# A change to a kernel

A Trainium2 kernel in raw Bass. Each change is traced through the code before it is run; then its result is given, and at the end why.

## The inputs

From the reference program:

~~~python
D_MODEL = 1024
BATCH = 1
SEQ = 256
DEPTH = 1
DEC_BATCH = 8
DEC_SEQ = 1
PAST_LEN = 2048
PAGE_SIZE = 128
HG_HEADS = 8
HG_KEY = 128
HG_VAL = D_MODEL // HG_HEADS
HG_KW = HG_HEADS * HG_KEY
HG_VW = HG_HEADS * HG_VAL
HG_CHUNK = 32
POOL_WINDOWS = (2, 4, 8, 16)
POOL_GROUPS = 4
POOL_W = D_MODEL
POOL_GW = POOL_W // POOL_GROUPS
POOL_BUF = 15
N_EXPERTS = 32
TOP_K = 4
D_FF = D_MODEL
SWIGLU_LIMIT = 7.0
SWIGLU_ALPHA = 1.702
MOE_BLOCK = 128
PLE_DIM = 256
EPS = 1e-6
IN_COLS = 2 * HG_KW + 2 * HG_VW + POOL_W + 2 * D_MODEL
kernel_name = "hgrn2_pool_gated_moe_ple_step"
_drawn_inputs = setup_inputs
def setup_inputs(seed: int = 0) -> dict:
    key = jax.random.key(seed)
    ks = iter(jax.random.split(key, 32))
    def nrm(shape, scale):
        return scale * jax.random.normal(next(ks), shape, jnp.float32)
    def gain(shape):
        return 1.0 + nrm(shape, 0.05)
    return {
        "x_prompt": nrm((BATCH, SEQ, D_MODEL), 1.0),
        "x_sample": nrm((DEC_BATCH, DEC_SEQ, D_MODEL), 1.0),
        "p_prompt": nrm((DEPTH, BATCH, SEQ, PLE_DIM), 1.0),
        "p_sample": nrm((DEPTH, DEC_BATCH, DEC_SEQ, PLE_DIM), 1.0),
        "state_hgrn": nrm((DEPTH, DEC_BATCH, HG_HEADS, HG_KEY, HG_VAL), 0.5),
        "state_pool": nrm((DEPTH, DEC_BATCH, POOL_BUF, POOL_W), 1.0),
        "g_mix": gain((DEPTH, D_MODEL)),
        "w_in": nrm((DEPTH, D_MODEL, IN_COLS), D_MODEL ** -0.5),
        "hg_lb_logits": nrm((DEPTH + 1, HG_KW), 0.1),
        "hg_norm": gain((DEPTH, HG_VAL)),
        "w_pool": nrm((DEPTH, POOL_GROUPS, POOL_GW, POOL_GW), POOL_GW ** -0.5),
        "pool_scale": gain((DEPTH, POOL_W)),
        "w_out": nrm((DEPTH, D_MODEL, D_MODEL), D_MODEL ** -0.5),
        "g_ffn": gain((DEPTH, D_MODEL)),
        "w_router": nrm((DEPTH, D_MODEL, N_EXPERTS), D_MODEL ** -0.5),
        "b_router": nrm((DEPTH, N_EXPERTS), 0.01),
        "w_gate": nrm((DEPTH, N_EXPERTS, D_MODEL, D_FF), D_MODEL ** -0.5),
        "b_gate": nrm((DEPTH, N_EXPERTS, D_FF), 0.01),
        "w_up": nrm((DEPTH, N_EXPERTS, D_MODEL, D_FF), D_MODEL ** -0.5),
        "b_up": nrm((DEPTH, N_EXPERTS, D_FF), 0.01),
        "w_down": nrm((DEPTH, N_EXPERTS, D_FF, D_MODEL), D_FF ** -0.5),
        "b_down": nrm((DEPTH, N_EXPERTS, D_MODEL), 0.01),
        "g_ple": gain((DEPTH, D_MODEL)),
        "w_ple_gate": nrm((DEPTH, D_MODEL, D_MODEL), D_MODEL ** -0.5),
        "w_ple_proj": nrm((DEPTH, PLE_DIM, D_MODEL), PLE_DIM ** -0.5),
        "g_final": gain((D_MODEL,)),
    }
def setup_inputs(seed=0):
    import zlib
    import numpy as np
    out = dict(_drawn_inputs(seed))
    spreads = {}
    factors = {'b_gate': 8.0, 'b_up': 8.0, 'b_down': 8.0, 'g_ple': 7.31}
    for name, (base, spread) in spreads.items():
        noise = np.random.default_rng([zlib.crc32(name.encode()), seed]).standard_normal(out[name].shape)
        drawn = base * np.exp(spread * noise) if base else spread * noise
        out[name] = __import__('jax').numpy.asarray(drawn.astype(out[name].dtype))
    for name, factor in factors.items():
        out[name] = (out[name] * factor).astype(out[name].dtype)
    return out
~~~

## The kernel

This version passes the check below. Parts that the changes do not touch are left out, as marked.

~~~python
from contextlib import ExitStack
import numpy as np
import concourse.bass as bass
from concourse import mybir
F32 = mybir.dt.float32
I32 = mybir.dt.int32
U32 = mybir.dt.uint32
ALU = mybir.AluOpType
ACT = mybir.ActivationFunctionType
AX_X = mybir.AxisListType.X
P = 128
D = 1024
SEQ = 256
NS = 8
T = SEQ + NS
TS = (P, P, NS)
NT = len(TS)
ORD = (2, 0, 1)
KD = D // P
H = 8
CH = 32
NCH = SEQ // CH
WINDOWS = (2, 4, 8, 16)
BUF = 15
NE = 32
TOPK = 4
CAP = 64
NBLK = -(-T // CAP)
NTAB = NBLK * NE + 2
LIMIT = 7.0
ALPHA = 1.702
EPS = 1e-6
FAR = 4096.0
HALF = 512
PLE = 256
GRAN = 2048
NGRAN = 3 * D * D // (P * GRAN)
# ... lines 38 to 43 stand in the diff
            ("u", 4096), ("u", 4608), ("gb", 6144), ("gb", 6656)]
NSLOT = 4
def bank_jobs():
    jobs = []
    def chunk(kind, n, pair, drains):
        for t in range(2):
            jobs.append(((kind, n, t), 2 * pair + t, drains[t]))
    jobs += [(("hT", 0, 0), 0, "a"), (("lb",), 7, "v"), (("hT", 0, 1), 1, "v")]
    jobs += [(("hT", 1, 0), 2, "a"), (("hT", 1, 1), 3, "v"), (("hT", 2, 0), 4, "v")]
    for kind, drain in (("q", "v"), ("f", "a")):
        for h in range(H):
            jobs.append(((kind, h), h % 4, drain))
    jobs.append((("gf",), 5, "v"))
    chunk("v", 0, 0, "av")
    jobs += [(("v", "s", j), 4, "v") for j in range(4)]
    chunk("v", 1, 1, "av")
    jobs.append((("os",), 7, "v"))
    jobs += [(("gT", c), c % 4, "v") for c in range(KD)]
    jobs += [(("gaT", c), c % 4, "a") for c in range(4)]
    for n in range(4):
        jobs.append((("score", n // 2, n % 2), 5 + n % 3, "v"))
    for n in range(4):
        jobs.append((("kT", n // 2, n % 2), 5 + (n + 1) % 3, "a"))
    jobs += [(("gaT", c), c % 4, "a") for c in range(4, KD)]
    for n in range(4):
        jobs += [(("dS", n // 2, n % 2, c), 4 + c, "v") for c in range(4)]
        jobs += [(("uT", c), c % 4, "a") for c in (2 * n, 2 * n + 1)]
    jobs += [(("o", t, half), 4 + 2 * t + half, "v") for t in range(2) for half in range(2)]
    jobs += [(("gbT", c), c % 3, "a") for c in range(4)]
# ... lines 73 to 82 left out
    jobs += [(("rank",), 4, "v"), (("wT",), 5, "a")]
# ... lines 84 to 92 left out
def build(nc, x_prompt, x_sample, p_prompt, p_sample, state_hgrn, state_pool, g_mix, w_in,
# ... lines 94 to 99 left out
    drain_count, before = {}, {}
    seen, last = {"a": 0, "v": 0}, {}
    for name, bank, e in jobs:
        seen[e] += 1
        drain_count[name] = seen[e]
        before[name] = last.get(bank)
        last[bank] = name
    with ExitStack() as ctx:
# ... lines 108 to 110 left out
        bank = [ctx.enter_context(nc.psum_tensor(f"bank{n}", [P, HALF], F32)) for n in range(8)]
        at = [0]
# ... lines 113 to 116 left out
        def view(start, floats, rows=P):
            return arena[0:rows, start:start + floats]
# ... lines 119 to 122 left out
        V = take(3 * D)
# ... lines 124 to 132 left out
        BAND = take(4 * (144 + P))
# ... lines 134 to 154 left out
        FS = take(64)
# ... lines 156 to 182 left out
        sums = [view(BAND, 544).rearrange("p (k t) -> p k t", k=2),
                view(G0 + KD * (T + 16), 544).rearrange("p (k t) -> p k t", k=2)]
# ... lines 185 to 201 left out
        bias_dd = view(V + HALF, HALF)
        xT_e = view(G12, D)
        y_sb = sig_sb = view(G12 + D, D)
        g_sb = actT = view(TMP, D)
        u_sb = act_sb = view(G0, D)
        comb = view(BAND, T)
# ... lines 208 to 218 left out
        small.at = 0
# ... lines 220 to 224 left out
        wT = view(FS, T)
# ... lines 226 to 358 left out
        def _(sp):
# ... lines 360 to 377 left out
            def load_experts(i, e, split=False):
                for at_ in range(2 * NGRAN * PER - (2 if split else 0)):
# ... lines 380 to 416 left out
            for at_ in range(19, 2 * NGRAN * PER):
# ... lines 418 to 421 left out
            with sp.Fori(1, PAIRS // PER - 1) as q:
                load_experts(PER * q, 2 * PER * q)
            load_experts(PAIRS - PER, NE - 2 * PER, split=True)
            for j in range(2):
                for one in range(2):
                    at_ = 2 * NGRAN * PER - 2 + one
                    sp.wait_ge(s_used, 2 * NGRAN * (PAIRS - PER) + at_ + 3)
                    done = s_gr[at_ % RING] if j else s_half[one]
                    sp.dma_start(gran[at_ % RING][:, j, :], source(at_, NE - 2 * PER)[:, j, :]).then_inc(done, 16)
# ... lines 431 to 433 left out
            with sp.If(more > 0):
                with sp.Fori(1, NBLK) as b:
                    with sp.Fori(0, PAIRS // PER) as q:
                        load_experts(b * PAIRS + PER * q, 2 * PER * q)
# ... lines 438 to 440 left out
        def _(pool):
# ... lines 442 to 507 left out
            for r in range(4):
                rows = slice(r * NE, (r + 1) * NE)
                pool.dma_start(bias_gu[rows], (b_gate, b_up)[r // 2][0][:, halves(r % 2)]).then_inc(ld["bias"], 16)
                pool.dma_start(bias_dd[rows], b_down[0][:, halves(r % 2)]).then_inc(ld["bdown"], 16)
# ... lines 512 to 514 left out
            for r in range(4):
                rows = slice(r * NE, (r + 1) * NE)
                step(pool.tensor_copy(esel[rows].rearrange("p (e c) -> p e c", e=2),
                                      ident[rows, r * NE:r * NE + 2].unsqueeze(2).to_broadcast([NE, 2, CAP])))
            for r in range(4):
                rows = slice(r * NE, (r + 1) * NE)
                step(pool.tensor_copy(eis[rows, 0:NBLK * NE].rearrange("p (b e) -> p b e", e=NE),
                                      ident[rows, rows].unsqueeze(1).to_broadcast([NE, NBLK, NE])))
            pool.memset(eis[:, NBLK * NE:NTAB], 0.0).then_inc(s_esel, 1)
            def finish(r1):
# ... lines 525 to 529 left out
                for t, first, n, parts_ in ((0, 12, 1, 2), (2, 14, 3, 1), (1, 16, 4, 3)):
                    s = stat[lanes(t), first:first + 1]
                    pool.wait_ge(s_sqf, 6 * r1 + n)
                    step(pool.tensor_scalar(s, s, EPS, None, ALU.add))
                    for c in range(1, parts_):
                        more_ = stat[lanes(t), first + c:first + c + 1]
# ... lines 536 to 544 left out
        def _(pe):
# ... lines 546 to 796 left out
            def every_other(k):
                first = 2 * P * (k // 2) + k % 2
                return slice(first, first + 2 * P - 1, 2)
# ... lines 800 to 839 left out
            keep_warm(1, bank[5])
            begin(("rank",))
            pe.wait_ge(s_rt, 1)
            def rank(t, lhs, rows, s, start, stop):
                return pe.matmul(bank[4][rows, t * NE:(t + 1) * NE], lhs, msk[lanes(s), s, :], start=start, stop=stop,
                                 skip_group_check=True)
            def count(s, start, stop):
                return pe.matmul(bank[4][0:8, 3 * NE:4 * NE], ones[lanes(s), 0:8], msk[lanes(s), s, :], start=start,
                                 stop=stop, skip_group_check=True)
            rank(0, before_t, slice(0, P), 0, True, True)
            rank(1, ones, slice(0, P), 0, False, False)
            rank(2, ones, slice(0, P), 0, False, False)
            for c in (0, 32):
                rank(2, before_t[0:NS, 0:NS], slice(c, c + NS), 2, False, False)
            count(0, False, False)
            count(2, False, False)
            keep_warm(1, bank[5])
            pe.wait_ge(s_rt, 2)
            rank(1, before_t, slice(0, P), 1, False, True)
            rank(2, ones, slice(0, P), 1, False, True)
            fill_done(count(1, False, True), ("rank",))
            keep_warm(2, bank[5])
            def turn_weights():
                pe.wait_ge(s_rt, 4)
                begin(("wT",))
                for t in range(NT):
                    for r in range(4):
                        ins = pe.matmul(bank[5][r * NE:(r + 1) * NE, toks(t)], wdn[lanes(t), t, :],
                                        ident[lanes(t), lanes(t)], start=True, stop=True, tile_position=(0, r * NE))
# ... lines 869 to 875 stand in the diff
                    pe.matmul(bank[2 + k % 4][:, toks(t)], x[lanes(t), t, k * P:(k + 1) * P], ident[lanes(t), lanes(t)],
                              start=(t == 0), stop=False, skip_group_check=True)
            def turn_embeddings():
                pe.wait_ge(ld["ptok"], 32)
                for k in range(2):
                    begin(("pT", k))
                    for t in range(NT):
                        ins = pe.transpose(job_bank(("pT", k))[:, toks(t)], ptok[lanes(t), t, k * P:(k + 1) * P],
                                           ident[lanes(t), lanes(t)])
                    fill_done(ins, ("pT", k))
            GATE, UP, AT, XG, Y, CT = bank[0:2], bank[2:4], bank[4:6], bank[6:8], bank[0:2], bank[7]
            def hp(one):
                return slice(CAP * one, CAP * one + CAP)
            def gather(ks, signal=None):
                for k in ks:
                    for t in range(2):
                        ins = pe.matmul(XG[k // 4][:, (k % 4) * P:(k % 4 + 1) * P], h2[:, t, every_other(k)], oh[:, t, :],
                                        start=(k % 4 == 0 and t == 0), stop=False, skip_group_check=True)
                        if signal and k % 4 == 0 and t == 0:
                            ins.then_inc(signal, 1)
            def gather_samples(halves_=range(2)):
                for k in range(4):
                    for c in halves_:
                        rows = slice(32 * c, 32 * c + NS)
                        ins = pe.matmul(XG[c][:, k * P:(k + 1) * P], h2[rows, 2, every_other(4 * c + k)], oh[rows, 2, :],
                                        start=False, stop=True, skip_group_check=True, tile_position=(32 * c, 0))
                        if k == 3:
                            ins.then_inc(s_xg, 1)
            def turn_half(out, src, c, signal=None):
                for j in range(4):
                    k = 4 * c + j
                    ins = pe.transpose(out[c][:, j * P:(j + 1) * P], src[:, every_other(k)], ident)
                    if signal and k == 0:
                        ins.then_inc(signal, 1)
                return ins
            def project(t, n):
                name = ("pp", t, n)
                begin(name)
                for k in range(2):
                    for j in ((n,) if t < 2 else range(4)):
                        ins = pe.matmul(piece(("pp", t, j)), pT[k][:, toks(t)], wproj[:, k, cols(t, j)],
# ... lines 917 to 923 stand in the diff
                        at_ = 2 * NGRAN * n + 8 * m + 2 * g + one
                        if isinstance(i0, int) and i0 == 0 and at_ in early:
                            pe.wait_ge(s_early[at_], 16)
                            yield early[at_]
                        elif isinstance(i0, int) and i0 == 0:
                            place = place_of(at_)
                            pe.wait_ge(s_gr[place], 16 if at_ <= 16 else 16 * ((at_ - 19) // RING + 2))
                            yield gran[place]
                        else:
                            pe.wait_ge(s_gr[at_ % RING], i0 * (16 * 2 * NGRAN // RING) + 16 * ((at_ - 19) // RING + 2))
                            yield gran[at_ % RING]
                def products(m, out, src, first, steps=range(4)):
                    for g in steps:
                        if m == 2 and g % 2 == 0:
                            pe.wait_ge(s_aTs, 2 * i + g // 2 + 1)
                        if opening and m == 0 and g == 2:
                            gather(range(4, KD))
                            gather_samples((1,))
                            keep_warm(2, bank[5])
                        if m == 0 and g == 2:
# ... lines 944 to 950 stand in the diff
                            pe.wait_ge(s_mixed, 8 * (i + 1))
                            project(2, 0)
                        if project_tiles and m == 1:
                            for half in ((), (0,), (1, 2), (3,))[g]:
                                project(half // 2, half % 2)
                        halved = last and (m, g) == (2, 3)
                        if halved:
                            w = [gran[(2 * NGRAN * PER - 2 + one) % RING] for one in range(2)]
                            for one in range(2):
                                pe.wait_ge(s_half[one], 16)
                        else:
                            w = list(granules(m, g))
                        for j in range(2):
                            if halved and j == 1:
                                w = list(granules(m, g))
                            k = 2 * g + j
                            for c in range(2):
                                if halved and j == 1 and c == 1:
                                    ins.then_inc(s_yh, 1)
                                for one in range(2):
                                    ins = pe.matmul(out[c][hp(one), :],
                                                    src[:, k * P + CAP * one:k * P + CAP * one + CAP],
                                                    w[one][:, j, halves(c)], start=(first and k == 0),
                                                    stop=(k == KD - 1))
                                    if m == 1 and k == 0 and c == 0 and one == 0:
                                        ins.then_inc(s_used, 1)
                                    if j == 1 and c == 1 and not (g == 3 and one == 1):
                                        ins.then_inc(s_used, 1)
                    return ins
                def biases(rs, n_esel):
                    pe.wait_ge(s_esel, n_esel)
                    for r in rs:
                        rows = slice(r * NE, (r + 1) * NE)
                        pe.matmul((GATE + UP)[r][:, :], esel[rows], bias_gu[rows], start=True, stop=False,
                                  tile_position=(r * NE, 0))
                def next_gate_steps():
                    biases(range(2), i + 2)
                    for g in range(3):
                        if g != 1:
                            pe.wait_ge(s_xe, 2 * i + 3 + g // 2)
                        w = list(granules(0, g, n + 1))
                        for j in range(2):
                            k = 2 * g + j
                            for c in range(2):
                                for one in range(2):
                                    ins = pe.matmul(GATE[c][hp(one), :],
                                                    xT_e[:, k * P + CAP * one:k * P + CAP * one + CAP],
                                                    w[one][:, j, halves(c)], start=False, stop=False)
                                    if j == 1 and c == 1:
                                        ins.then_inc(s_used, 1)
                if opening:
                    for name in (("lg", 0), ("lg", 1), ("xq", 0, 0), ("x1", 1, 0)):
                        wait_drained(pe, name)
                    pe.wait_ge(ld["bias"], 64)
                    biases(range(4), i + 1)
                    pe.wait_ge(s_xe, 1)
                elif alone:
                    pe.wait_ge(s_xe, 2 * i + 1)
                    pe.wait_ge(s_mixed, 8 * (i + 1))
                    biases(range(4), i + 1)
                products(0, GATE, xT_e, False, range(0 if opening or alone else 3, 4)).then_inc(s_gate, 1)
                if not (opening or alone):
                    pe.wait_ge(s_mixed, 8 * (i + 1))
                    biases(range(2, 4), i + 1)
                products(1, UP, xT_e, False).then_inc(s_up, 1)
# ... lines 1016 to 1022 stand in the diff
                    gather_samples((0,))
                pe.wait_ge(s_actr, i + 1)
                pe.wait_ge(s_mixed, 8 * (i + 1))
                if project_tiles:
                    wait_drained(pe, ("pp", 1, 1))
                for c in range(2):
                    turn_half(AT, act_sb, c, s_used if last else None).then_inc(s_aT, 1)
                pe.wait_ge(s_ohw, i + 1)
                for t in range(NT):
                    ins = pe.transpose(CT[:, toks(t)], ohw[lanes(t), t, :], ident[lanes(t), lanes(t)])
                ins.then_inc(s_cT, 1)
                products(2, Y, actT, True).then_inc(s_y, 1)
                pe.wait_ge(s_c, i + 1)
                if not last:
                    gather(range(4, KD), s_used)
                    gather_samples((1,))
# ... lines 1039 to 1049 stand in the diff
                    mix(range(4), (2, 3, 4, 5, 6, 7, 0, 1))
                    pe.wait_ge(s_ys, 2 * i + 2)
                    mix(range(4, KD), (2, 3, 4, 5, 6, 7, 0, 1))
                    finish("")
                else:
                    pe.wait_ge(s_ys, 2 * i + 2)
                    if not alone:
                        next_gate_steps()
# ... lines 1058 to 1064 stand in the diff
                        pe.wait_ge(s_mixed, 8 * (i + 1) + k - 3)
                        mix((k,), (2, 3, 4, 5, 2, 3, 4, 5))
            def finish(r):
                blocks = NBLK if r else 1
                def turn_back(t):
                    pe.wait_ge(s_mixed, 8 * (blocks * PAIRS + 1))
                    for half in range(2):
                        name = ("xr" + r, t, half)
                        begin(name)
                        for j in range(4):
                            ins = pe.transpose(job_bank(name)[lanes(t), j * P:(j + 1) * P], xt[:, 4 * half + j, toks(t)], ident)
                        fill_done(ins, name)
                def gate(t, half):
                    name = ("pg" + r, t, half)
                    begin(name)
                    for k in range(KD):
                        for n in ((half,) if t < 2 else range(4)):
                            ins = pe.matmul(gate_piece(r, t, n), xT[:, k, toks(t)], gran[k // 2][:, k % 2, gate_cols(t, n)],
                                            start=(k == 0), stop=(k == KD - 1))
                            if k == KD - 1:
                                fill_done(ins, ("pg" + r, t, n))
                def first_gate(ks):
                    for k in ks:
                        if k % 2 == 0:
                            pe.wait_ge(s_ple[k // 2], 32 if r else 16)
                        pe.wait_ge(s_xTk, (KD if r else 0) + k + 1)
                        if k == 0:
                            pe.wait_ge(s_mixed, 8 * (NBLK * PAIRS + 1) if r else 8 * PAIRS + 2)
                        for half in range(2):
                            name = ("pg" + r, 0, half)
                            if k == 0:
                                begin(name)
                            ins = pe.matmul(gate_piece(r, 0, half), xT[:, k, toks(0)],
                                            gran[k // 2][:, k % 2, gate_cols(0, half)],
                                            start=(k == 0), stop=(k == KD - 1))
                            if k == KD - 1:
                                fill_done(ins, name)
                first_gate(range(4))
                turn_back(0)
                first_gate(range(4, 6))
                turn_back(2)
                turn_back(1)
                first_gate(range(6, KD))
                gate(2, 0)
                gate(1, 0)
                gate(1, 1)
                gate(1, 2)
            pe.wait_ge(s_oh, 1)
            pe.wait_ge(s_h2s, 1)
            pe.wait_ge(s_h2l, 1)
            for t in range(2):
                wait_drained(pe, ("xq", 1, t))
# ... lines 1117 to 1124 stand in the diff
            pair(PAIRS - PER, 1, last=True)
            more = pe.value_load(flag)
            with pe.If(more > 0):
                pe.wait_ge(s_out, 64)
                pe.wait_ge(s_oh, PAIRS + 1)
                gather(range(KD))
                gather_samples()
                with pe.Fori(1, NBLK) as b:
                    with pe.Fori(0, PAIRS // PER) as q:
                        for n in range(PER):
                            pair(b * PAIRS + PER * q, n, alone=True)
                pe.wait_ge(s_xe, 2 * NBLK * PAIRS + 2)
                finish("2")
        @block.scalar
        def _(act):
            def copy_out(name, dst, src):
                wait_filled(act, name)
                drain_done(act.activation(dst, src, ACT.Copy), name)
            def turned(tag, dst, tiles=range(NT)):
                for t in tiles:
                    for half in range(2 if t < 2 else 1):
                        name = (tag, t, half)
                        if drainer[name] == "a":
                            turned_bank(name, dst, copy_out)
            chain = [0]
            def rms(s, n, done, lane=0):
                act.wait_ge(s_act, chain[0])
                act.activation(s, s, ACT.Sqrt, bias=eps[lane:lane + s.shape[0]], scale=1.0 / n).then_inc(done, 1)
            def sum_squares(src, dst, s):
# ... lines 1154 to 1270 left out
            rms(stat[32:32 + NS, 16:24], P, s_osq, 32)
            def pool_gate(blocks):
                for c in blocks:
                    name = ("gbT", c)
                    wait_filled(act, name)
                    drain_done(act.activation(gbT[:, c, :], job_bank(name)[:, 0:T], ACT.Sigmoid), name)
            pool_gate(range(4))
            for half in range(2):
                name = ("ur", half)
                copy_out(name, urows[:, halves(half)], job_bank(name)[0:BUF + NS, :])
            pool_gate(range(4, KD))
            squares(lambda t: h2[:, t, :], 1, (2, 0))
            act.wait_ge(s_rows, 4)
            act.activation(h2[32:32 + NS, 2, :], h2[0:NS, 2, :], ACT.Copy).then_inc(s_h2s, 1)
            squares(lambda t: h2[:, t, :], 1, (1,))
            act.wait_ge(s_rinv, 1)
            act.activation(h2[:, 1, :], x[:, 1, :], ACT.Copy, scale=stat[:, 5:6]).then_inc(s_h2l, 1)
            act.activation(stat[:, 31:32], eps, ACT.Exp)
            act.wait_ge(s_rt, 3)
            act.activation(exw, exw, ACT.Exp).then_inc(s_rta, 1)
            def rows_in(i, c):
                act.wait_ge(s_xg, 2 * i + c + 1)
                for k in range(4 * c, 4 * c + 4):
                    ins = act.activation(xT_e[:, k * P:(k + 1) * P], bank[6 + c][:, (k % 4) * P:(k % 4 + 1) * P], ACT.Copy,
                                         scale=gffn[:, k:k + 1])
                ins.then_inc(s_xe, 1)
            def projected(t, n):
                name = ("pp", t, n)
                copy_out(name, pps[t][lanes(t), cols(t, n)], piece(name))
            def times_gain(pairs, done):
# ... lines 1301 to 1312 stand in the diff
                    for n in range(4):
                        projected(2, n)
                    for t in range(2):
                        for n in range(2):
                            projected(t, n)
                if last:
                    times_gain(PAIRS - 1, s_xTg)
                if not last:
                    rows_in(i + 1, 0)
                act.wait_ge(s_cT, i + 1)
                act.activation(comb, bank[7][:, 0:T], ACT.Copy).then_inc(s_c, 1)
                if last:
                    act.wait_ge(s_yh, 1)
                    act.activation(y_sb[:, halves(0)], bank[0][:, :], ACT.Copy).then_inc(s_yhs, 1)
                else:
                    act.wait_ge(s_y, i + 1)
                    act.activation(y_sb[:, halves(0)], bank[0][:, :], ACT.Copy).then_inc(s_ys, 1)
                    rows_in(i + 1, 1)
            def finish(r):
                first = 3 if r else 0
                def sum_x(t):
                    wait_drained(act, ("xr" + r, t, 1))
                    if t != ORD[1]:
                        act.wait_ge(s_sq3, first + (0, 2, 1)[t])
                    act.activation(sq[lanes(t)], xo[lanes(t), t, :], ACT.Square, scale=1.0 / 32,
                                   accum_out=stat[lanes(t), 8 + t:9 + t]).then_inc(s_sq3, 1)
                def gated(t, n):
                    name, c = ("pg" + r, t, n), (32 * n if t == 2 else 0)
                    wait_filled(act, name)
# ... lines 1342 to 1344 left out
                def sum_final(t, n, c):
                    w = gate_cols(t, n) if t < 2 else slice(0, D)
                    nth = 6 * (1 if r else 0) + (0, 3, 2)[t] + n
                    act.wait_ge(s_xfin, nth + 1)
                    if (t, n) == (0, 0):
                        act.wait_ge(s_sq3, first + 3)
                    else:
                        act.wait_ge(s_sqf, nth)
                    act.activation(sq[lanes(t), w], xo[lanes(t), t, w], ACT.Square, scale=1.0 / 32,
                                   accum_out=stat[lanes(t), c:c + 1]).then_inc(s_sqf, 1)
                if r:
                    times_gain(NBLK * PAIRS, s_xTk)
                for t in (0, 2, 1):
                    sum_x(t)
                gated(0, 0)
                gated(0, 1)
                for n in range(4):
                    gated(2, n)
                for n in range(2):
                    sum_final(0, n, 12 + n)
                sum_final(2, 0, 14)
                gated(1, 0)
                sum_final(1, 0, 16)
                gated(1, 1)
                sum_final(1, 1, 17)
                gated(1, 2)
                sum_final(1, 2, 18)
                act.wait_ge(s_fin, 3 * (1 if r else 0) + 3)
                act.wait_ge(s_xog, (1 if r else 0) + 1)
# ... lines 1374 to 1381 stand in the diff
            finish("")
            more = act.value_load(flag)
            with act.If(more > 0):
                act.wait_ge(s_out, 64)
                rows_in(PAIRS, 0)
                rows_in(PAIRS, 1)
                with act.Fori(1, NBLK) as b:
                    with act.Fori(0, PAIRS) as e:
                        pair(b * PAIRS + e)
                finish("2")
        @block.vector
        def _(dve):
            chain = [0]
            def step(ins):
                chain[0] += 1
                ins.then_inc(s_dve, 1)
                dve.wait_ge(s_dve, chain[0])
            def copy_out(name, dst, src):
                wait_filled(dve, name)
                drain_done(dve.tensor_copy(dst, src), name)
            def turned(tag, dst, tiles=range(NT)):
                for t in tiles:
                    for half in range(2 if t < 2 else 1):
                        name = (tag, t, half)
                        if drainer[name] == "v":
                            turned_bank(name, dst, copy_out)
            dve.wait_ge(s_const, 1)
            dve.wait_ge(s_x[2], 16)
            step(dve.tensor_tensor(htok[0:NS, 2, :], x[0:NS, 2, :], x[0:NS, 2, :], ALU.mult))
# ... lines 1411 to 1611 left out
            def by_expert(rows):
                return rows.rearrange("p t (e c) -> p t e c", e=2)
# ... lines 1614 to 1649 left out
            def logits(c, t):
                rows = slice(c, c + TS[t])
                return dve.scalar_tensor_tensor(lg[rows, t, :], job_bank(("lg", t % 2))[rows, t * NE:(t + 1) * NE],
                                                stat[rows, 4 + t:5 + t], br_b[rows], ALU.mult, ALU.add)
# ... lines 1654 to 1674 left out
            dve.tensor_tensor(exw, top[:, :, 0:TOPK], top[:, :, 0:1].to_broadcast([P, NT, TOPK]), ALU.subtract)\
               .then_inc(s_rt, 1)
            one_hot = [P, NT, TOPK, NE]
            dve.wait_ge(s_rt, 2)
            dve.memset(slot_tab[:, :, NBLK * NE:NTAB], 0.0)
            wait_filled(dve, ("rank",))
            def slots_of(b):
                return dve.scalar_tensor_tensor(slot_tab[:, :, b * NE:(b + 1) * NE],
                                                bank[4][:, 0:NT * NE].rearrange("p (t e) -> p t e", t=NT),
                                                FAR - CAP * b, msk, ALU.add, ALU.mult)
            step(slots_of(0))
            select_tokens(0)
            dve.wait_ge(s_rta, 1)
            step(dve.tensor_reduce(ssum, exw, AX_X, ALU.add))
            step(dve.reciprocal(rsum, ssum))
            step(dve.tensor_tensor(exw, exw, rsum.to_broadcast([P, NT, TOPK]), ALU.mult))
            step(dve.tensor_tensor(hit, hit, exw.unsqueeze(3).to_broadcast(one_hot), ALU.mult))
            dve.tensor_reduce(wdn, hit.rearrange("p t k e -> p t e k"), AX_X, ALU.add).then_inc(s_rt, 1)
            def first_rows_in(c):
                dve.wait_ge(s_xg, c + 1)
                dve.tensor_tensor(xT_e[:, halves(c)].rearrange("p (k c) -> p k c", k=4),
                                  bank[6 + c][:, :].rearrange("p (k c) -> p k c", k=4),
                                  gffn[:, 4 * c:4 * c + 4].unsqueeze(2).to_broadcast([P, 4, P]), ALU.mult).then_inc(s_xe, 1)
            first_rows_in(0)
            for b in range(1, NBLK):
                slots_of(b)
            step(dve.tensor_reduce(stat[0:8, 16:17], bank[4][0:8, 3 * NE:4 * NE], AX_X, ALU.max))
            drain_done(dve.tensor_scalar(flag, stat[0:1, 16:17], CAP + 0.5, None, ALU.is_gt), ("rank",))
            dve.memset(wt_tab[:, :, NBLK * NE:NTAB], 0.0)
# ... lines 1704 to 1710 stand in the diff
                weigh_tokens(i)
                dve.wait_ge(s_ohw, i + 1)
                if not last:
                    select_tokens(i + 1)
                dve.wait_ge(s_gate, i + 1)
                for c in range(2):
                    ins = dve.tensor_scalar(g_sb[:, halves(c)], bank[c][:, :], LIMIT, None, ALU.min)
                ins.then_inc(s_gclip, 1)
                dve.wait_ge(s_gsig, i + 1)
                dve.tensor_tensor(g_sb, g_sb, sig_sb, ALU.mult).then_inc(s_dloop, 1)
                if first:
                    wait_drained(dve, ("wT",))
                    dve.memset(stat[:, 20:21], 0.0).then_inc(s_mixed, 8)
                    dve.wait_ge(s_esel, 1)
                dve.wait_ge(s_up, i + 1)
                for c in range(2):
                    ins = dve.tensor_scalar(u_sb[:, halves(c)], bank[2 + c][:, :], LIMIT, -LIMIT, ALU.min, ALU.max)
                ins.then_inc(s_uclip, 1)
                if not last:
                    select_experts(i + 1)
                dve.wait_ge(s_dloop, i + 1)
                dve.wait_ge(s_uclip, i + 1)
                dve.scalar_tensor_tensor(act_sb, u_sb, 1.0, g_sb, ALU.add, ALU.mult).then_inc(s_actr, 1)
                for c in range(2):
                    dve.wait_ge(s_aT, 2 * i + c + 1)
                    dve.tensor_copy(actT[:, halves(c)], bank[4 + c][:, :]).then_inc(s_aTs, 1)
                dve.wait_ge(s_y, i + 1)
                dve.tensor_copy(y_sb[:, halves(1)], bank[1][:, :]).then_inc(s_ys, 2 if last else 1)
                if last:
# ... lines 1740 to 1747 left out
                else:
                    for k in range(KD):
                        src = bank[2 + k % 4][:, 0:T]
                        dve.wait_ge(s_mix, 8 * i + k + 1)
                        if first:
# ... lines 1753 to 1757 left out
            def finish(r):
# ... lines 1759 to 1762 left out
                        wait_filled(dve, name)
                        drain_done(dve.tensor_copy(xo[lanes(t), t, halves(half)], job_bank(name)[lanes(t), :]), name)
                def final(t, w, n):
                    wait_drained(dve, ("pg" + r, t, n))
                    o = pgs[lanes(t), t, w]
                    step(dve.tensor_tensor(o, pps[t][lanes(t), w], o, ALU.mult))
                    dve.tensor_tensor(xo[lanes(t), t, w], xo[lanes(t), t, w], o, ALU.add).then_inc(s_xfin, 1)
                def scale(t, w, c):
                    dve.wait_ge(s_fin, 3 * r1 + (1, 3, 2)[t])
                    b = stat[lanes(t), c:c + 1]
                    dve.scalar_tensor_tensor(yout[lanes(t), t, w], xo[lanes(t), t, w], b, gfin_b[lanes(t), w],
                                             ALU.mult, ALU.mult).then_inc(s_yout, 1)
                for t in (0, 2, 1):
                    rows_of_x(t)
                dve.wait_ge(s_r3, 4 * r1 + 3)
                for c in range(1, 4):
                    ins = dve.tensor_copy(stat[32 * c:32 * c + NS, 10:11], stat[0:NS, 10:11])
                ins.then_inc(s_r3, 1)
                dve.wait_ge(ld["gfin"], 32 if r else 16)
                final(0, halves(0), 0)
                final(0, halves(1), 1)
                final(2, slice(0, D), 3)
                scale(0, slice(0, D), 13)
                scale(2, slice(0, D), 14)
                final(1, halves(0), 0)
                dve.wait_ge(s_xfin, 6 * r1 + 4)
                dve.tensor_tensor(pgs[:, 1, halves(0)], xo[:, 1, halves(0)], gfin_b[:, halves(0)], ALU.mult)\
                   .then_inc(s_xog, 1)
                final(1, gate_cols(1, 1), 1)
# ... lines 1792 to 1799 stand in the diff
            with dve.If(more > 0):
                dve.wait_ge(s_out, 64)
                select_tokens(PAIRS)
                select_experts(PAIRS)
                with dve.Fori(1, NBLK) as b:
                    with dve.Fori(0, PAIRS) as e:
                        pair(b * PAIRS + e)
                finish("2")
_INS = ["x_prompt", "x_sample", "p_prompt", "p_sample", "state_hgrn", "state_pool", "g_mix", "w_in",
        "hg_lb_logits", "hg_norm", "w_pool", "pool_scale", "w_out", "g_ffn", "w_router", "b_router", "w_gate",
        "b_gate", "w_up", "b_up", "w_down", "b_down", "g_ple", "w_ple_gate", "w_ple_proj", "g_final"]
_OUTS = [(1, SEQ, D), (NS, 1, D), (1, 1, H, P, P), (1, 1, BUF, D), (1, NS, H, P, P), (1, NS, BUF, D)]
def kernel(**inputs):
    import concourse.bacc as _bacc
    from concourse.bass_utils import run_bass_kernel_spmd as _run
    nc = _bacc.Bacc("TRN2", target_bir_lowering=False, num_devices=1)
    arrays, args = {}, []
    for name in _INS:
        a = np.ascontiguousarray(inputs[name])
        arrays[f"in_{name}_dram"] = a
        args.append(nc.dram_tensor(f"in_{name}_dram", a.shape, mybir.dt.from_np(a.dtype), kind="ExternalInput").ap())
    for i, shape in enumerate(_OUTS):
        args.append(nc.dram_tensor(f"out_{i}_dram", shape, F32, kind="ExternalOutput").ap())
    build(nc, *args)
    r = _run(nc, [arrays], core_ids=[0])
    return tuple(r.results[0][f"out_{i}_dram"] for i in range(len(_OUTS)))
~~~

## The check

Each version is built for the chip and then run in the instruction-level simulator with its race detector on. The run must end, and the outputs must be finite and agree with the reference within bounds. A version can fail by a data race, a semaphore race, a deadlock, NaN or inf, wrong values, a read of memory that it has not written, or a refusal by the build. The simulator fills memory that was never written with NaN and refuses most reads of bytes that still belong to an earlier tile. The race detector takes semaphore waits and drains, with what follows from them, as order. Queue order serves between TensorE's matmuls and transposes, except in the row-tile case below; on another engine it does not order a compute instruction's write after an earlier compute instruction's read, whatever the distance. It also counts as data races, when nothing orders them, two engines on one PSUM bank and 32-partition quadrant, reads included; two matmuls from different row tiles of one tiling mode into one bank and quadrant; and two Pool instructions in which different Q7 cores both read or both write the same 16 partitions, the cores being counted from each operand's start partition. A wait on an engine's compute instruction covers its earlier compute instructions. Most reads of SBUF or PSUM bytes last written under another tensor's name are refused, padding included.

## Change 1, to the kernel above

~~~diff
--- before.py
+++ after.py
@@ -38,6 +38,7 @@
 RING = 16
 PAIRS = NE // 2
 PER = 2
+LATE = 10
 assert PER * 2 * NGRAN % RING == 0 and PAIRS % (2 * PER) == 0
 W_CHUNKS = [("q", 0), ("q", 512), ("f", 1024), ("f", 1536), ("v", 2048), ("v", 2560),
             ("g", 3072), ("g", 3584), ("ga", 5120), ("ga", 5632),
@@ -869,7 +870,7 @@
                 fill_done(ins, ("wT",))
             def down_bias(k):
                 rows = slice(k // 4 * NE, (k // 4 + 1) * NE)
-                pe.matmul(bank[2 + k % 4][:, 0:T], bias_dd[rows, (k % 4) * P:(k % 4 + 1) * P], wT[rows, :], start=True,
+                pe.matmul(bank[2 + k % 4][:, 0:T], bias_dd[rows, (k % 4) * P:(k % 4 + 1) * P], wT[rows, :], start=False,
                           stop=False, skip_group_check=True, tile_position=(rows.start, 0))
             def turn_x1(k):
                 for t in range(NT):
@@ -917,7 +918,7 @@
                                         start=(k == 0), stop=(k == 1))
                         if k == 1:
                             fill_done(ins, ("pp", t, j))
-            def pair(i0, n, opening=False, second=False, last=False, project_tiles=False, alone=False):
+            def pair(i0, n, opening=False, late=False, last=False, project_tiles=False, alone=False):
                 i = i0 + n
                 def granules(m, g, n=n):
                     for one in range(2):
@@ -944,7 +945,7 @@
                             pe.wait_ge(s_xe, 2 * i + 2)
                         if opening and m == 1 and g == 0:
                             turn_weights()
-                        if second and m == 1 and g == 3:
+                        if late and m == 1 and g == 3:
                             turn_embeddings()
                         if project_tiles and m == 1 and g == 0:
                             pe.wait_ge(ld["wproj"], 16)
@@ -1016,7 +1017,7 @@
                 if project_tiles:
                     wait_drained(pe, ("pp", 2, 3))
                 if not last:
-                    if second:
+                    if late:
                         wait_drained(pe, ("pT", 1))
                     pe.wait_ge(s_oh, i + 2)
                     gather(range(4), s_used)
@@ -1039,11 +1040,10 @@
                 def mix(ks, banks):
                     for k in ks:
                         out = bank[banks[k]][:, 0:T]
-                        if opening:
+                        if late:
                             turn_x1(k)
-                        if second:
                             down_bias(k)
-                        pe.matmul(out, y_sb[:, k * P:(k + 1) * P], comb, start=not (opening or second), stop=True,
+                        pe.matmul(out, y_sb[:, k * P:(k + 1) * P], comb, start=not late, stop=True,
                                   skip_group_check=True).then_inc(s_mix, 1)
                 if last:
                     pe.wait_ge(s_yhs, 1)
@@ -1058,7 +1058,7 @@
                     if opening:
                         for name in (("wT",), ("rank",)):
                             wait_drained(pe, name)
-                    if second:
+                    if late:
                         pe.wait_ge(ld["bdown"], 64)
                     mix(range(4), (2, 3, 4, 5))
                     for k in range(4, KD):
@@ -1117,8 +1117,13 @@
             gather(range(4))
             gather_samples((0,))
             pair(0, 0, opening=True)
-            pair(0, 1, second=True)
-            with pe.Fori(1, PAIRS // PER - 1) as q:
+            pair(0, 1)
+            with pe.Fori(1, LATE // PER) as q:
+                for n in range(PER):
+                    pair(PER * q, n)
+            pair(LATE, 0)
+            pair(LATE, 1, late=True)
+            with pe.Fori(LATE // PER + 1, PAIRS // PER - 1) as q:
                 for n in range(PER):
                     pair(PER * q, n)
             pair(PAIRS - PER, 0, project_tiles=True)
@@ -1301,12 +1306,12 @@
                 act.wait_ge(s_mixed, 8 * (pairs + 1))
                 for k in range(KD):
                     act.activation(xT[:, k, :], xt[:, k, :], ACT.Copy, scale=gple[:, k:k + 1]).then_inc(done, 1)
-            def pair(i, first=False, second=False, last=False, project_tiles=False):
+            def pair(i, first=False, late=False, last=False, project_tiles=False):
                 if first:
                     copy_out(("wT",), wT, bank[5][:, 0:T])
                 act.wait_ge(s_gclip, i + 1)
                 act.activation(sig_sb, g_sb, ACT.Sigmoid, scale=ALPHA).then_inc(s_gsig, 1)
-                if second:
+                if late:
                     for k in range(2):
                         copy_out(("pT", k), pT[k], job_bank(("pT", k))[:, 0:T])
                 if project_tiles:
@@ -1374,8 +1379,10 @@
                 act.activation(yout[:, 1, halves(0)], pgs[:, 1, halves(0)], ACT.Copy,
                                scale=stat[:, 18:19]).then_inc(s_yout_a, 1)
             pair(0, first=True)
-            pair(1, second=True)
-            with act.Fori(2, PAIRS - PER) as i:
+            with act.Fori(1, LATE + 1) as i:
+                pair(i)
+            pair(LATE + 1, late=True)
+            with act.Fori(LATE + 2, PAIRS - PER) as i:
                 pair(i)
             pair(PAIRS - PER, project_tiles=True)
             pair(PAIRS - 1, last=True)
@@ -1704,7 +1711,7 @@
             dve.wait_ge(s_rt, 4)
             step(dve.tensor_copy(wt_tab[:, :, 0:NBLK * NE].rearrange("p t (b e) -> p t b e", e=NE),
                                  wdn.unsqueeze(2).to_broadcast([P, NT, NBLK, NE])))
-            def pair(i, first=False, second=False, last=False):
+            def pair(i, first=False, last=False):
                 if first:
                     first_rows_in(1)
                 dve.wait_ge(s_xg, 2 * i + 2)
@@ -1792,8 +1799,7 @@
                 final(1, gate_cols(1, 2), 2)
                 scale(1, halves(1), 18)
             pair(0, first=True)
-            pair(1, second=True)
-            with dve.Fori(2, PAIRS - 1) as i:
+            with dve.Fori(1, PAIRS - 1) as i:
                 pair(i)
             pair(PAIRS - 1, last=True)
             more = dve.value_load(flag)
~~~

### Trace

1. The hunks, in diff order.
- `LATE = 10`: a new constant.
- `down_bias`: `start=True` becomes `start=False`; banks 2-5, `bias_dd`, `wT`.
- `pair` on PE: `second` is renamed `late`; `turn_embeddings` (the `pT` jobs) and the `("pT", 1)` drain wait follow it.
- `mix`: `turn_x1` and `down_bias` both run under `late`, into one bank; the product's flag is `start=not late`.
- `ld["bdown"]` is awaited under `late`.
- PE pair list: pair 1 is plain, a loop, pairs 10 and 11 (`late`), a loop.
- ACT: the rename and the pair list. DVE: `second` is dropped, and one loop covers 1 to `PAIRS - 2`.

2. Trip counts. `PAIRS` is 16 and `PER` is 2. PE runs 0 and 1, then `Fori(1, 5)` gives q = 1..4, pairs 2..9. Then come 10 and 11, then `Fori(6, 7)` gives q = 6, pairs 12 and 13, then 14 and 15. ACT runs 0, then `Fori(1, 11)` for 1..10, then 11, then 12 and 13, then 14 and 15. DVE runs 0, 1..14, 15. All three run 16 pairs, and the late pair is i = 11 on both PE and ACT. This agrees.

3. Granule waits at pairs 10 and 11. `i0` is the integer 10, not 0, so the last branch is taken: `i0 * (16 * 2 * NGRAN // RING)`. `NGRAN` is 12, so the multiplier is 24 and the base is 240. For `at_ = 24` (pair 11's first) the place is 8 and the wait is 240 + 16 * (5 // 16 + 2) = 272. The loop form with `PER * q` gives the same at q = 5. Pair 9's `next_gate_steps` uses n + 1 = 2, so `at_` starts at 48 over base 8 * 24 = 192; place 0, 192 + 16 * (29 // 16 + 2) = 240. Pair 10's m = 0, g = 3 continues from that set. `s_used` increments are per pair and do not depend on `late`, since `s_used if last` is unchanged and the gather's signal sits under `not last`. The producer's counting is not disturbed.

4. Do the `pT` jobs move past another job on their bank? They are filled once, at i = 11, and drained by ACT at i = 11. The later jobs on PE are the `pp` ones at pair 14 and those of `finish`, still afterwards. Drain counts in `drain_count` follow job order: `wT` at pair 0, `pT`, then `pp`. ACT's order is the same: `copy_out(("wT",)...)`, `pT`, `projected`. The wait `wait_drained(pe, ("pT", 1))` precedes the gather in the same pair. ACT waits `s_gclip` >= 12, then runs the sigmoid, then the copies; PE reaches g = 3 of UP after `s_gate`, so neither waits on the other in a circle. Closed.

5. Does pair 0's value of `xt` remain right? Before, pair 0's mix was `turn_x1` plus `y_sb`, and pair 1's was the bias plus `y_sb`. Now pair 0's product has `start=not late` = True, so banks 2-5 are cleared of bits and overwritten at columns 0:264. DVE's `if first:` arm is unchanged, though its body is left out. Pair 11 adds the residual and the bias once. No printed read of `xt` falls between pair 0 and `times_gain`, which waits `s_mixed`. The sum is the same up to rounding order.

6. Accumulation bits at i = 11. `turn_x1(k)` starts with `start=(t == 0)` on columns 0:128; by the Trainium skill's PSUM page, this clears bits over the whole bank on the written quadrants. Tile 1 (columns 128:256) and tile 2 (256:264) find clear bits and overwrite. `down_bias` with `start=False` adds on all 264 columns, and the product adds as well. The arithmetic closes.

7. Lifetime of `x`, `wT` and `bias_dd`. These must now last until pair 11. `wT` lies at `FS`, `bias_dd` at `V + HALF`, and `comb` at `BAND`. Printed writers inside pairs are `xT_e`, `y_sb`, `g_sb`, `u_sb`, `comb`, `ohw`, `actT` and `xt`; `pps` is written at pair 14. The placement of `pps`, `ptok` and `wproj`, and most of the loads issued by SP and Pool, are left out, so no fault is charged here.

8. Row tiles within `mix` at i = 11. `turn_x1(k)` ends with t = 2: `x[lanes(2), 2, ...]` against `ident[lanes(2), lanes(2)]`. `TS[2]` is 8, and `h2[0:NS, 2, :]` puts those tokens on partitions 0-7. This matmul contracts 8 rows at start partition 0 with 128 output columns: a 32-row tile at row 0.
Next is `down_bias(k)`, with `rows = slice(k // 4 * NE, ...)` and `tile_position=(rows.start, 0)`. For k = 0..3 the rows are 0:32, row tile 0. For k = 4..7 the rows are 32:64, row tile 32, with 128 output columns again.

9. Do these two share a bank and quadrant? At k = 4, `banks[4]` is 2, since `mix((k,), (2, 3, 4, 5, 2, 3, 4, 5))` is used. `turn_x1(4)` writes `bank[2 + 4 % 4]` = bank 2, and `down_bias(4)` writes bank 2 columns 0:264, all four quadrants in both. Both have 32 rows by 128 columns, so they are one tiling mode with row tiles 0 and 32. They even overlap on columns 256:264, where the second has to add to the first.

10. Is anything between them? The calls are adjacent: `turn_x1(k)` then `down_bias(k)`, with no wait. The full-height matmuls of t = 0 and 1 come before, not between. The `s_mixed` wait for k = 4 precedes `turn_x1`. Queue order on TensorE does not serve across row tiles, and the PSUM page says that two TensorE writes from different row tiles of one mode into one bank × quadrant raise a collision.

11. Could the tile of the 8-row matmul be the full array, since it passes no `tile_position`? `rank(2, before_t[0:NS, 0:NS], slice(c, c + NS), ...)` writes rows 32:40 without a position, which requires a column tile at 32; the tile is thus taken from the operands. `turn_x1`'s 8 rows would then round to a 32-row tile. How the builder sizes it is not printed, and this is the remaining doubt.

12. Other places where row tiles meet. `gather_samples` sends row tile 0 to `XG[0]` and row tile 32 to `XG[1]`, one per bank. `biases` gives each of its four row tiles its own bank. Before the change, `turn_x1` and `down_bias` used the banks in different pairs, with DVE's drain between. Only the merged `mix` puts two row tiles into a bank.

13. Weighing. Counts, deadlock and arithmetic close. The fault is steps 8-10: at pair 11, k = 4, bank 2 is written from row tile 0 and then row tile 32 with only queue order between. It is met on every schedule if the 8-row matmul takes a 32-row tile. The forecast is a data race.

Verdict before the run: it fails with a data race (chance of passing: 27 in 100).

### Result

The version failed with a data race.

~~~text
PsumBankConflict: PSUM bank conflict (core 0): PE WRITE(bank2) and the earlier PE WRITE(bank2) both use PSUM bank 2, partitions 0-31, and nothing orders them: the earlier instruction is PE instruction #2723 and engine PE is only synchronized with PE instructions through #2705. PSUM collision: two Tensor Engine matmuls from different row tiles (stationary operands at SBUF partitions 0 and 32, tiling mode 32x128) write the same PSUM bank quadrant (partitions 0-127 and 0-127) without ordering. The PE array runs different row tiles of one tiling mode concurrently; on trn2 this is NRT error 1004 (PSUM_COLLISION) at 4 or more fp32 columns per matmul and silently wrong sums at 1-2 columns.
Prior Instruction I-3577 :  PE Matmult out=[dt.float32@bank2_set+256:[[512, 128], [1, 8]]] in=[dt.float32@arena_set+50560:[[53208, 8], [1, 8]], dt.float32@arena_set+27136:[[53208, 8], [1, 128]]] start_tensor_calc=False stop_tensor_calc=False tile_size=(32, 128) tile_position=(0, 0) 
Current Instruction I-3578 :  PE Matmult out=[dt.float32@bank2_set:[[512, 128], [1, 264]]] in=[dt.float32@arena_set+1755435:[[53208, 32], [1, 264]], dt.float32@arena_set+1743488:[[53208, 32], [1, 128]]] start_tensor_calc=False stop_tensor_calc=False tile_size=(32, 128) tile_position=(32, 0) 
~~~

## Trying a fix

Steps 8-10 found it: instruction #2723, I-3577, is `turn_x1(4)`'s sample matmul in row tile 0; I-3578 is `down_bias(4)` in row tile 32, both in bank 2. PE's order reaches only #2705. A repair must put DVE's drain of each bank between them.

~~~diff
--- before.py
+++ after.py
@@ -871,5 +871,5 @@
             def down_bias(k):
                 rows = slice(k // 4 * NE, (k // 4 + 1) * NE)
-                pe.matmul(bank[2 + k % 4][:, 0:T], bias_dd[rows, (k % 4) * P:(k % 4 + 1) * P], wT[rows, :], start=False,
+                pe.matmul(bank[2 + k % 4][:, 0:T], bias_dd[rows, (k % 4) * P:(k % 4 + 1) * P], wT[rows, :], start=True,
                           stop=False, skip_group_check=True, tile_position=(rows.start, 0))
             def turn_x1(k):
@@ -919,5 +919,5 @@
                         if k == 1:
                             fill_done(ins, ("pp", t, j))
-            def pair(i0, n, opening=False, late=False, last=False, project_tiles=False, alone=False):
+            def pair(i0, n, opening=False, turning=False, late=False, last=False, project_tiles=False, alone=False):
                 i = i0 + n
                 def granules(m, g, n=n):
@@ -1041,8 +1041,9 @@
                     for k in ks:
                         out = bank[banks[k]][:, 0:T]
+                        if turning:
+                            turn_x1(k)
                         if late:
-                            turn_x1(k)
                             down_bias(k)
-                        pe.matmul(out, y_sb[:, k * P:(k + 1) * P], comb, start=not late, stop=True,
+                        pe.matmul(out, y_sb[:, k * P:(k + 1) * P], comb, start=not (turning or late), stop=True,
                                   skip_group_check=True).then_inc(s_mix, 1)
                 if last:
@@ -1122,5 +1123,5 @@
                 for n in range(PER):
                     pair(PER * q, n)
-            pair(LATE, 0)
+            pair(LATE, 0, turning=True)
             pair(LATE, 1, late=True)
             with pe.Fori(LATE // PER + 1, PAIRS // PER - 1) as q:
~~~

Pair 10 adds the residual and pair 11 the bias, so pair 11's wait for `s_mixed` >= 96 follows DVE's drain of every bank from pair 10. `start=True` in `down_bias` clears the bits again, and each term is added once. The open risk is lifetime: `x`, `wT` and `bias_dd` must last until these pairs, and loads that could overwrite them are left out. That keeps the chance moderate. Chance of passing: 73 in 100.

The patched version passed the check.

The run confirms that the two row tiles now meet only across an order. The patch cures the fault and gives up the merge: the residual is added in pair 10, the bias in pair 11. "A repair must put DVE's drain" is too strong: a wait, before the second matmul, on a semaphore that the first increments on completion would order them too. The count of 96 rests partly on left-out DVE lines. The patched version was not run on a chip.

## Why change 1 failed

The rule is in the check's text, and the trace takes it from the PSUM page too: TensorE queue order does not serve across row tiles of one tiling mode in one bank and quadrant. Before the change, `turn_x1` ran in pair 0 and `down_bias` in pair 1, with DVE's drain and the `s_mixed` waits between. The fault is one that trn2 has too: the skill page gives error 1004 as measured at 4 or more columns per matmul. This kernel itself was not run on one.

The trace in hindsight. The forecast was right, and steps 8 to 10 decided it.

Step 12's "Only the merged `mix` puts two row tiles into a bank" is false. In the first kernel, `down_bias(0)` (rows 0:32) and `down_bias(4)` (rows 32:64) already both wrote bank 2, ordered by DVE's drain and the `s_mixed` wait.

Step 7's "Printed writers inside pairs are" omits, among others, `pT[k]`, which ACT copies in the late pair, `wT` and `stat[:, 20:21]`, which are written in pair 0, and `xT`, which ACT's `times_gain` writes in the last pair.

The result settles step 11's doubt: the 8-row matmul has `tile_size=(32, 128)`. Steps 4, 5 and 7 rested partly on left-out lines. The patched version shows, in the simulator, `x` lasting to pair 10 and the bias operands to pair 11.

To carry over. When matmul groups that used a bank in different rounds are merged into one accumulation, compare, for every k, the row tiles of all short-contraction matmuls that no completion wait separates, neighbours or not, because TensorE queue order does not cover different row tiles of one tiling mode in one bank and quadrant.
